# A change to a kernel

A Trainium2 kernel in raw Bass. Each change is traced through the code before it is run; then its result is given, and at the end why.

## The inputs

From the reference program:

~~~python
D_MODEL = 1024
BATCH = 1
SEQ = 256
DEPTH = 2
N_MIXERS = 2
N_A_LAYERS = (DEPTH + 1) // 2
N_B_LAYERS = DEPTH // 2
EPS = 1e-6
HG_HEADS = 6
HG_KDIM = 128
HG_VDIM = 128
HG_CHUNK = 64
HG_F = HG_HEADS * HG_KDIM
HG_V = HG_HEADS * HG_VDIM
MLA_HEADS = 6
MLA_Q_LORA = 384
MLA_KV_LORA = 256
MLA_NOPE = 128
MLA_ROPE = 64
MLA_QK = MLA_NOPE + MLA_ROPE
MLA_VDIM = 128
ROPE_THETA = 10000.0
Q_BLOCK = 128
MEM_LEN = 256
MEM_HEADS = 4
MEM_HDIM = 64
MEM_W = MEM_HEADS * MEM_HDIM
MIX_W = 768
OUT_W = MIX_W + MEM_W
HG_IN_W = 2 * HG_F + 2 * HG_V + MEM_W
MLA_IN_W = MLA_Q_LORA + MLA_KV_LORA + MLA_ROPE + MEM_W
D_FF = 2816
CONV_W = 3
DEPTH_2 = 1
CHUNK = 64
D_PLE = 256
D_CONV = 512
CONV_WIDTH = 31
N_HEADS_GLA = 4
D_GLA_K = 256
D_GLA_V = 512
HEAD_K = D_GLA_K // N_HEADS_GLA
HEAD_V = D_GLA_V // N_HEADS_GLA
GATE_RANK = 16
GATE_TAU = 16.0
D_MIX = D_CONV + D_GLA_V
D_IN = 2 * D_CONV + 2 * D_GLA_K + 2 * D_GLA_V + GATE_RANK
_drawn_inputs = setup_inputs
def setup_inputs(seed=0):
    out = dict(first_inputs(seed))
    for name, value in second_inputs(seed + 1).items():
        if name != "x":
            out[name + "_2"] = value
    return out
def setup_inputs(seed=0):
    import zlib
    import numpy as np
    out = dict(_drawn_inputs(seed))
    spreads = {}
    factors = {'mix_norm_g': 3.113,
     'mem_norm_g': 8.0,
     'mem_q_norm_g': 8.0,
     'mem_k_norm_g': 8.0,
     'conv_b': 2.706,
     'hg_out_norm_g': 4.366,
     'mla_qa_norm_g': 8.0,
     'mla_kva_norm_g': 8.0,
     'mla_q_norm_g': 8.0,
     'mla_k_norm_g': 8.0,
     'ffn1_norm_2': 3.646,
     'conv_b_2': 17.719,
     'conv_ln_g_2': 128.215,
     'conv_ln_b_2': 200.0,
     'gate_b_2': 5.132,
     'gla_norm_2': 31.392,
     'ffn2_norm_2': 27.147,
     'ple_norm_2': 200.0,
     'ffn_norm_g': 3.608,
     'mix_norm_2': 3.178,
     'gate_w_up_2': 2.836,
     'p_2': 4.297,
     'ple_w_gate_2': 6.14,
     'ple_w_proj_2': 4.305}
    for name, (base, spread) in spreads.items():
        noise = np.random.default_rng([zlib.crc32(name.encode()), seed]).standard_normal(out[name].shape)
        drawn = base * np.exp(spread * noise) if base else spread * noise
        out[name] = __import__('jax').numpy.asarray(drawn.astype(out[name].dtype))
    for name, factor in factors.items():
        out[name] = (out[name] * factor).astype(out[name].dtype)
    return out
~~~

## The kernel

This version passes the check below. Parts that the changes do not touch are left out, as marked.

~~~python
from contextlib import ExitStack
import numpy as np
import concourse.bass as bass
from concourse import mybir
F32 = mybir.dt.float32
F32R = mybir.dt.float32r
BF16 = mybir.dt.bfloat16
I32 = mybir.dt.int32
U8 = mybir.dt.uint8
ALU = mybir.AluOpType
ACT = mybir.ActivationFunctionType
AX = mybir.AxisListType.X
P = 128
S = 256
T = S // P
D = 1024
KT = D // P
EPS = 1e-6
UNIT = 3072
PIECE = UNIT // 3
NC3 = UNIT // KT
SLOTS = 3
D_FF = 2816
CH = D_FF // P
FFN_UNITS = CH + 1
HEADS = 6
HW = HEADS * P
MEM_HEADS, MEM_HD, MEM_W = 4, 64, 256
# ... lines 29 to 35 stand in the diff
U_F = 0
U_MEM0 = 2
U_Q = 4
U_I = 6
# ... lines 40 to 48 left out
U_FFN2 = U_FFN1 + FFN_UNITS
U_IN2 = U_FFN2 + FFN_UNITS
U_OUT2 = U_IN2 + 7
U_FFN3 = U_OUT2 + 3
U_PROJ = U_FFN3 + FFN_UNITS
# ... lines 54 to 72 left out
NM = MX + P
# ... lines 74 to 83 left out
class Count:
    def __init__(self, sem):
        self.sem, self.n, self.turn, self.per = sem, 0, None, 0
    def inc(self, ins):
        ins.then_inc(self.sem, 1)
        self.n += 1
        return self.n
    def at(self, n):
        return n if self.turn is None else self.turn * self.per + n
# ... lines 93 to 97 left out
def build(nc, stream, vectors, masks, x_in, mem_in, pos_in, ple_in, fin_in, out):
    with ExitStack() as ctx:
# ... lines 100 to 102 left out
        def sem(name):
            if name not in sems:
                sems[name] = ctx.enter_context(nc.semaphore(name))
            return sems[name]
        raw = sb("raw", [P, SLOTS, UNIT])
        w_hi = sb("w_hi", [P, SLOTS, UNIT], F32R)
        w_lo = sb("w_lo", [P, SLOTS, UNIT], F32R)
        x = sb("x", [P, T, D])
        h_both = sb("h_both", [P, KT, 2, S], F32R)
        h_hi, h_lo = h_both[:, :, 0, :], h_both[:, :, 1, :]
# ... lines 113 to 117 left out
        msk = sb("msk", [P, NM], U8)
        zero = sb("zero", [P, P], BF16)
        trig = sb("trig", [P, 2, T, HALF])
        small = sb("small", [P, 208])
        mk_flat = sb("mk_sq", [P, T * MEM_W])
        arena = sb("arena", [P, 9984])
        ps = ctx.enter_context(nc.psum_tensor("ps", [P, 8, 512], F32))
        def V(name, i=0, n=1):
            a, w = _cols[name]
            return vec[:, a + i:a + i + n]
# ... lines 128 to 140 left out
        sq_out, rb = A(7168, 4, 512), A(5632, S)
        NORM = small[:, 200:202]
# ... lines 143 to 161 left out
        C_FACTOR, Q_SCALE, K_SCALE = small[:, 160:164], small[:, 164:166], small[:, 166:168]
# ... lines 163 to 176 left out
        ga, gs, glu, cy = A(0, 4, S), A(1024, 4, S), A(2048, 4, S + TAPS - 1), A(3192, 4, S)
        gq, gk, glr = A(4216, 2, S), A(4728, 2, S), A(5240, S)
        gv, gr, la = A(5496, T, 512), A(6520, T, 512), A(7544, T, 256)
# ... lines 180 to 182 left out
        ep, en, ec, qd = [A(512 * i, 2, S) for i in range(4)]
        kd, ke = A(7544, 2, S), mk_sq
        qu, ku = gq, gk
        csq = A(2048, 4, S)
        q7, k7 = A(8056, 2, P), A(8312, 2, P)
        gA = [room(kflat, 512 * i, (4, P)) for i in range(2)]
# ... lines 189 to 196 left out
        rings = [sem(f"raw_loaded{i}") for i in range(SLOTS)]
        s_hi, s_lo, s_used = sem("hi_ready"), sem("lo_ready"), sem("unit_used")
        s_evac, s_chain = sem("unit_evacuated"), sem("dve_chain")
        FFNS = ((U_FFN0, "cw0"), (U_FFN1, "cw1"), (U_FFN2, None), (U_FFN3, None))
        UP0 = (0, CH, None, None)
        FFN_NORM = (1, 3, 4, 6)
# ... lines 203 to 215 left out
            return sem("half_free"), n if r is None else r * 6 + n
        def part_at(r, i, j):
            return parts(r, i, j) + 1
# ... lines 219 to 225 stand in the diff
        PROJ_BANKS = (4, 2, 1, 3)
# ... lines 227 to 240 stand in the diff
        def left(v, m):
            return v.rearrange("p h (b z m) -> p (h b) z m", z=2, m=m)[:, :, 0, :]
        block = ctx.enter_context(nc.Block())
        @block.sync
        def _(sp):
# ... lines 246 to 261 left out
            def turns(a, b):
                with sp.Fori(0, b - a) as i:
                    for s in range(SLOTS):
                        u = a * SLOTS + SLOTS + s
                        sp.wait_ge(s_lo, i * 9 + (3 * (u - SLOTS) + 3))
                        sp.dma_start(raw[:, s, :], stream[bass.ds(i * SLOTS + u, 1)].rearrange("a p n -> p (a n)"))\
                            .then_inc(rings[s], 16)
            def one(u):
                sp.wait_ge(s_lo, (u - SLOTS) * 3 + 3)
                sp.dma_start(raw[:, u % SLOTS, :], stream[SWAPPED.get(u, u)]).then_inc(rings[u % SLOTS], 16)
            at = 1
            for a, b in ((U_UQ // SLOTS, U_UKV // SLOTS + 1), (U_OUT2 // SLOTS, (U_OUT2 + 2) // SLOTS + 1)):
# ... lines 274 to 276 left out
                at = b
# ... lines 278 to 286 left out
        def _(pool):
            pool.memset(zero[:, :], 0.0).then_inc(sem("zero_set"), 1)
            pool.wait_ge(sem("memT_lo_done"), 2)
            pool.memset(A(4608, HEADS * S), 0.0).then_inc(sem("r_zero"), 1)
# ... lines 291 to 296 stand in the diff
        @block.tensor
        def _(pe):
            def pieces(u, end):
                return u * 3 + -(-end // PIECE)
            def three(o, lh, ll, rh, rl, start, stop):
                pe.matmul(o, lh, rh, start=start, stop=False, skip_group_check=True)
                pe.matmul(o, lh, rl, start=False, stop=False, skip_group_check=True)
                return pe.matmul(o, ll, rh, start=False, stop=stop, skip_group_check=True)
            def full(o, l, r, start=True, stop=True):
                return pe.matmul(o, l, r, start=start, stop=stop, skip_group_check=True)
            def rows(u, c0, n, banks, ah, al, kts=KT, width=NC3, col=0, norm=None, part=None):
                s = u % SLOTS
                for k in range(*(part or (0, kts))):
                    r = slice(k * width + c0, k * width + c0 + n)
                    if k == 0 or pieces(u, r.stop) > pieces(u, r.stop - width):
                        pe.wait_ge(s_lo, pieces(u, r.stop))
                    if norm is not None and k == 2:
                        turn_rest(norm)
                    if norm is not None:
                        pe.wait_ge(sem("hT_ready"), KT * norm + k + 1)
# ... lines 317 to 321 left out
            def cols(u, j, o, norm=None):
                s = u % SLOTS
                for k in range(KT):
                    r = slice(k * NC3 + j * P, k * NC3 + j * P + P)
                    if k == 0 or pieces(u, r.stop) > pieces(u, r.stop - NC3):
                        pe.wait_ge(s_lo, pieces(u, r.stop))
                    if norm is not None:
                        pe.wait_ge(sem("hT_ready"), KT * norm + k + 1)
                    m = three(o, w_hi[:, s, r], w_lo[:, s, r], h_hi[:, k, :], h_lo[:, k, :], k == 0, k == KT - 1)
                return m
            def norm(i):
                if i:
                    warm(WARM)
                for k in range(KT):
                    for t in range(T):
                        if k == 0:
                            pe.wait_ge(sem("factors_done"), T * EARLY.index(i) + t + 1)
                        m = full(ps[:, 4 + k // 2, (k % 2) * S + t * P:(k % 2) * S + (t + 1) * P],
                                 x[:, t, k * P:(k + 1) * P], diag[:, t, :])
                    if k % 2:
                        m.then_inc(sem("xT_ready"), 1)
            def kt_major(u, ah, al, ready, banks=(0, 1, 2, 3), norm=None, units=((0, 1, 2), (3, 4, 5), (6, 7)),
                         midway=None):
                def part(k, e, s, n, start, last):
# ... lines 346 to 375 left out
            def turn_rest(i):
                pe.wait_ge(sem("hT_ready"), KT * i + 4)
                turn(i, 2)
                turn(i, 3)
# ... lines 380 to 391 left out
            def spread(i):
                pe.wait_ge(sem("late_factors"), LATE.index(i) + 1)
                for t in range(T):
                    m = full(ps[:, 7, t * P:(t + 1) * P], NORM[:, t:t + 1].to_broadcast([P, P]), ident)
                m.then_inc(sem("rb_ready"), 1)
            def ffn(i):
                U0, n0 = FFNS[i][0], i * CH
# ... lines 399 to 435 left out
                        pe.wait_ge(sem("hT_ready"), KT * FFN_NORM[i] + k + 1)
# ... lines 437 to 572 left out
                        pe.wait_ge(sem("hT_ready"), k + 1)
# ... lines 574 to 669 left out
            def c_transposes(i0, i1):
                for i in range(i0, i1):
                    src = cq[:, :, i * P:(i + 1) * P] if i < 3 else ckv[:, :, (i - 3) * P:(i - 2) * P]
# ... lines 673 to 696 left out
            def head_S(h):
# ... lines 698 to 700 left out
                bank = ps[:, h % 2, :]
# ... lines 702 to 733 left out
            rows(U_UQ, 384, 384, (6, 0), y_hi, y_lo, 3, 768).then_inc(s_used, 1)
# ... lines 735 to 738 left out
            keys_values(2, (7, 1)).then_inc(s_used, 1)
            pe.wait_ge(s_evac, EV[U_UQ])
            head_S(0)
            pe.wait_ge(sem("k_sums"), 2)
            rows(R_UQ1, 0, 384, (6, 5), y_hi, y_lo, 3, 384).then_inc(s_used, 1)
            pe.wait_ge(s_evac, EV[R_UKV])
            head_T(1)
            for i in range(2, HEADS + 1):
# ... lines 747 to 749 left out
                if i == 2:
                    pe.wait_ge(s_evac, EV[R_UQ1])
# ... lines 752 to 769 left out
                    pe.wait_ge(sem("mla_e_done"), HEADS)
                if k == 4:
                    ma_transposes(1)
# ... lines 773 to 787 stand in the diff
                    pe.wait_ge(s_evac, EV[U_IN2 + 2])
                    for t in range(T):
                        m = full(ps[:, 7, t * 256:(t + 1) * 256], glr[:, t * P:(t + 1) * P], V("gup", 0, 256))
                    m.then_inc(sem("gate_ready"), 1)
            def conv(a, b):
                for n in range(a, b):
                    i, tap = PE_TAPS[n]
                    pe.wait_ge(sem("tap_ready"), n + 1)
                    o = ps[:, 5, (3 - i) * S:(4 - i) * S]
                    full(o, tapd[:, n % 7, :], glu[:, i, tap:tap + S], tap == 0,
                         tap == (TAPS if i == 3 else SHARED) - 1).then_inc(sem("tap_used"), 1)
            pe.wait_ge(sem("la_done"), 1)
            for f in range(2):
                for t in range(T):
                    m = full(ps[:, 6, f * S + t * P:f * S + (t + 1) * P], la[:, t, f * P:(f + 1) * P], tri)
            m.then_inc(sem("cum_ready"), 1)
            pe.wait_ge(sem("glu3_ready"), 1)
            def pair_scores(bank, lhs, rhs):
                for par in range(2):
                    r = slice(par * 64, par * 64 + 64)
                    for f in range(2):
                        for t in range(T):
                            tt = slice(t * P, (t + 1) * P)
# ... lines 811 to 836 stand in the diff
                for h in range(G_HEADS):
                    par, f = h % 2, h // 2
                    o, hs = ps[:, 6 + t, h * P:(h + 1) * P], slice(h * P, (h + 1) * P)
                    if t:
# ... lines 841 to 847 stand in the diff
                    for n, pair in enumerate((1, 0)):
                        pe.wait_ge(sem("go_done"), n + 1)
                        for h in (2 * pair, 2 * pair + 1):
                            for t in range(T):
# ... lines 852 to 857 stand in the diff
                        m = full(ps[:, 7, 0:S], ones, cy[:, i, :], i == 0, i == 3)
                    m.then_inc(sem("mean_ready"), 1)
                elif at == 2:
# ... lines 861 to 865 left out
                elif at == 3:
# ... lines 867 to 870 left out
                pe.wait_ge(sem("y_ready"), KT * 2 + at + 1)
# ... lines 872 to 874 left out
            for k in range(2):
                pe.wait_ge(s_lo, pieces(U_PROJ, (k + 1) * D))
# ... lines 877 to 883 left out
            m.then_inc(s_used, 1)
            pe.wait_ge(sem("hT_ready"), KT * 7 + KT)
# ... lines 886 to 890 left out
            for k in range(KT):
                pe.wait_ge(s_lo, pieces(U_GATE + k // 3, (k % 3) * D + D))
# ... lines 893 to 901 left out
        def _(act):
            evac = Count(s_evac)
            def copy(o, i, scale=1.0):
                return act.activation(o, i, ACT.Copy, scale=scale)
# ... lines 906 to 918 left out
            def split(u):
                for p in range(3):
                    hi(None, u, p)
            def unit(u, *moves):
                split(u + 2)
                evac_only(u, *moves)
            def evac_only(u, *moves):
                act.wait_ge(s_used, u + 1)
                for move in moves[:-1]:
                    move()
                evac.inc(moves[-1]())
            def norm_a(i, between=None):
                for b in range(4 if i else 2):
                    t, half = LAST[b] if i else (0, b)
                    r = slice(half * 512, half * 512 + 512)
                    if i:
                        act.wait_ge(sem("x_done"), 4 * (i - 1) + b + 1)
                    elif b == 0:
                        act.wait_ge(sem("x_loaded0"), 16)
                    c = 2 * t + half
                    act.activation(junk[:, t, r], x[:, t, r], ACT.Square, scale=D ** -0.5,
                                   accum_out=small[:, c:c + 1]).then_inc(sem("ss_done"), 1)
                if between:
                    hi(None, between, 2)
            def late_norm(i, gain):
                def square(n):
# ... lines 945 to 947 left out
                    act.activation(sq_out[:, n, :], x[:, t, half * 512:half * 512 + 512], ACT.Square, scale=D ** -0.5,
                                   accum_out=small[:, c:c + 1]).then_inc(sem("ss_done"), 1)
                def high(k):
                    act.wait_ge(sem("xT_ready"), 4 * i + k // 2 + 1)
                    copy(h_hi[:, k, :], ps[:, XT_BANK[k % 4], (k // 4) * S:(k // 4) * S + S], V(gain, k)).then_inc(sem("h_hi_done"), 1)
# ... lines 953 to 955 left out
                    high(k)
                square(2)
                square(3)
# ... lines 959 to 965 stand in the diff
                    if k == 4 and midway:
                        midway()
                    act.wait_ge(sem("xT_ready"), 4 * i + k // 2 + 1)
                    copy(h_hi[:, k, :], ps[:, 4 + k // 2, (k % 2) * S:(k % 2) * S + S], V(gain, k)).then_inc(sem("h_hi_done"), 1)
            def ffn(i):
                (U0, cw), n0 = FFNS[i], i * CH
                def at(r, n, per=3):
                    return n if r is None else r * per + n
                def body(r, j):
                    g = j % 3
                    if cw:
# ... lines 977 to 979 left out
                        if whole(r, i, j):
                            act.wait_ge(sem("up_ready"), at(r, n0 + j + 1))
# ... lines 982 to 984 left out
                        for z in range(2):
                            act.wait_ge(*product_done(r, i, j, z))
                            act.activation(cv[:, g, z * S:(z + 1) * S], tu[:, g, z * S:(z + 1) * S], ACT.Identity,
                                           scale=w(4 * z + 2), bias=w(4 * z + 3)).then_inc(sem("ev_done"), 1)
                        if r is not None or j < CH - 1:
                            hi(r, U0 + j + 2, 1)
                        act.wait_ge(sem("conv_done"), at(r, n0 + j + 1))
                        act.activation(sa[:, g, :], cv[:, g, 0:S], ACT.Silu).then_inc(sem("silu_done"), 1)
                    else:
                        both = whole(r, i, j)
                        if both:
                            act.wait_ge(sem("up_ready"), at(r, n0 + j + 1))
# ... lines 997 to 1002 left out
                        act.activation(sa[:, g, :], tu[:, g, 0:S], ACT.Silu).then_inc(sem("silu_done"), 1)
# ... lines 1004 to 1060 left out
            act.activation(memn[:, 0:4, :].rearrange("p a b -> p (a b)"), mem[:, 0, :], ACT.Square,
                           scale=D ** -0.5, accum_out=small[:, 6:7]).then_inc(sem("mss_done"), 1)
# ... lines 1063 to 1109 left out
            def tok(dst, b, n, a=0, col=0):
                return [lambda t=t: copy(dst[:, t, a:a + n], ps[:, b + t, col:col + n]) for t in range(T)]
            def normed(dst, banks, n):
                return [lambda t=t: copy(dst[:, t, 0:n], ps[:, banks[t], 0:n], NORM[:, t:t + 1]) for t in range(T)]
# ... lines 1114 to 1159 left out
            act.wait_ge(sem("late_factors"), LATE.index(2) + 1)
# ... lines 1161 to 1178 left out
            def query_sums(banks, g, junk_):
                def one(t, h):
                    i, a = q_stat(t, 2 * g + h), h * QK
                    return act.activation(junk_[2 * t + h], ps[:, banks[t], a:a + QK], ACT.Square,
                                          scale=Q_SCALE[:, t:t + 1], accum_out=small[:, i:i + 1])
# ... lines 1184 to 1204 left out
            def head_E(h):
# ... lines 1206 to 1210 left out
                for t, (o, a, b) in enumerate(((p[:, 0, :], 0, P), (v, P, 3 * P))):
                    f = q_factor(t, h)
                    m = act.activation(o, ps[:, h % 2, a:b], ACT.Exp, bias=small[:, 96 + c + t:97 + c + t],
                                       scale=small[:, f:f + 1], accum_out=small[:, 112 + c + t:113 + c + t])
# ... lines 1215 to 1232 left out
            act.wait_ge(s_evac, EV[U_UQ])
            head_T(0)
            hi(None, U_OUT1, 0)
            act.wait_ge(s_used, R_UKV + 1)
            evac.inc(keys_values(2, (7, 1)))
            head_E(0)
            act.wait_ge(s_evac, EV[R_UKV])
            act.wait_ge(s_used, R_UQ1 + 1)
# ... lines 1241 to 1264 left out
            late_norm(3, "ffn1")
            hi(None, U_OUT1 + 4, 1)
            hi(None, U_OUT1 + 4, 2)
            ffn(1)
            late_norm(4, "ffn2")
# ... lines 1270 to 1293 stand in the diff
            act.activation(g_abs, g_abs, ACT.Exp, scale=-1.0).then_inc(sem("ga2"), 1)
            act.wait_ge(sem("ga2"), 1)
            act.activation(g_abs, g_abs, ACT.Ln, bias=1.0).then_inc(sem("g_ln_done"), 1)
            def tap_diags(a, b):
                for n in range(a, b):
                    i, tap = PE_TAPS[n]
                    if n >= 7:
# ... lines 1301 to 1307 stand in the diff
            act.activation(ep, cum, ACT.Exp, scale=1.0 / 16)
# ... lines 1309 to 1329 stand in the diff
                    i = t * G_HEADS + h
# ... lines 1331 to 1343 stand in the diff
            for n, i in enumerate(GLA_ORDER[4:]):
                act.wait_ge(sem("yn_done"), n + 1)
                act.activation(csq[:, i, :], cy[:, i, :], ACT.Silu, scale=V("lng", i), bias=V("lnb", i)).then_inc(sem("cs_done"), 1)
                act.wait_ge(sem("cs_done"), n + 1)
                copy(y_hi[:, i, :], csq[:, i, :]).then_inc(sem("y_hi_done"), 1)
            split(U_OUT2 + 3)
            hi(None, U_OUT2 + 4, 0)
            late_norm(6, "ffn3")
            hi(None, U_OUT2 + 4, 1)
            hi(None, U_OUT2 + 4, 2)
            ffn(3)
            act.wait_ge(sem("pleT_ready"), 1)
            copy(y_hi[:, 3:5, :].rearrange("p a b -> p (a b)"), ps[:, 7, :]).then_inc(sem("ple_hi_done"), 1)
# ... lines 1357 to 1364 left out
            act.wait_ge(sem("late_factors"), LATE.index(7) + 1)
            def end_sigmoid(n):
                t, half = ENDS[n]
                act.wait_ge(sem("gate_sum"), n + 1)
                act.activation(sg[:, t, half * 512:half * 512 + 512], ps[:, GATE_BANKS[2 * t + half], :], ACT.Sigmoid,
                               scale=NORM[:, t:t + 1]).then_inc(sem("sg_done"), 1)
# ... lines 1371 to 1387 left out
        def _(dve):
            chain = Count(s_chain)
# ... lines 1390 to 1392 left out
            def lo(r, u, p):
                if u >= UNITS:
                    return
                n = 3 * u + p + 1
                dve.wait_ge(s_hi, n if r is None else r * 9 + n)
                s = u % SLOTS
                a = extent(u, p) if r is None else slice(p * PIECE, (p + 1) * PIECE)
                dve.tensor_tensor(w_lo[:, s, a], raw[:, s, a], w_hi[:, s, a], ALU.subtract).then_inc(s_lo, 1)
            def split(u):
                for p in range(3):
                    lo(None, u, p)
# ... lines 1404 to 1423 left out
            def norm_a(i, between=None):
# ... lines 1425 to 1441 left out
            def norm_b(i, gain, midway=None):
                for k in range(KT):
                    if k == 4 and midway:
                        midway()
                    dve.wait_ge(sem("h_hi_done"), 8 * i + 2 * (k // 2) + 2)
                    m = dve.scalar_tensor_tensor(h_lo[:, k, :], ps[:, 4 + k // 2, (k % 2) * S:(k % 2) * S + S],
                                                 V(gain, k), h_hi[:, k, :], ALU.mult, ALU.subtract)
                    m.then_inc(sem("hT_ready"), 1)
            def residual(i, u, parts, scale=1.0):
                for n in parts:
                    t, half = LAST[n]
                    r = slice(half * 512, half * 512 + 512)
                    if n < 3:
                        dve.wait_ge(sem("sum_ready"), 3 * i + n + 1)
                    else:
                        dve.wait_ge(s_used, u + 1)
                    dve.scalar_tensor_tensor(x[:, t, r], ps[:, 2 * t + half, :], scale, x[:, t, r],
                                             ALU.mult, ALU.add).then_inc(sem("x_done"), 1)
            def late_norm(i, gain, u, scale=1.0, piece=None):
                for k in range(KT):
                    if k in (0, 2):
                        residual(i - 1, u, (k, k + 1), scale)
                    if k == 0 and piece is not None:
                        lo(None, piece, 0)
                    dve.wait_ge(sem("h_hi_done"), 8 * i + k + 1)
                    m = dve.scalar_tensor_tensor(h_lo[:, k, :], ps[:, XT_BANK[k % 4], (k // 4) * S:(k // 4) * S + S],
                                                 V(gain, k), h_hi[:, k, :], ALU.mult, ALU.subtract)
                    m.then_inc(sem("hT_ready"), 1)
            def late_factors(i):
                dve.wait_ge(sem("ss_done"), 4 * i + 2)
                v = small[:, 192:196].rearrange("p (t h) -> p t h", h=2)
                link(dve.scalar_tensor_tensor(small[:, 196:198], v[:, :, 0], EPS, v[:, :, 1], ALU.add, ALU.add))
                rsqrt(NORM, None, 2, small[:, 196:198], small[:, 198:200], done=sem("late_factors"))
            def ffn(i):
                (U0, cw), n0 = FFNS[i], i * CH
                def at(r, n, per=3):
                    return n if r is None else r * per + n
                def body(r, j):
# ... lines 1480 to 1494 left out
                    if cw:
                        marks = []
                        for tap in (1, 0):
                            for z in range(2):
# ... lines 1499 to 1502 left out
                                if tap:
                                    dve.wait_ge(sem("ev_done"), at(r, 2 * (n0 + j) + z + 1, 6))
                                else:
                                    dve.wait_ge(s_chain, chain.at(marks[z]))
# ... lines 1507 to 1514 left out
                        dve.wait_ge(s_chain, chain.at(marks[2]))
# ... lines 1516 to 1521 left out
                    dve.wait_ge(sem("silu_done"), at(r, n0 + j + 1))
                    if r is None and j == CH - 1:
# ... lines 1524 to 1533 left out
                        lo(None, U0 + j + 2, 2)
                        return
                    dve.tensor_tensor(gg[:, g, :], sa[:, g, :], other, ALU.mult).then_inc(sem("gate_done"), 1)
                    lo(r, U0 + j + 2, 2)
                    dve.wait_ge(sem("g_hi_done"), at(r, n0 + j + 1))
                    dve.tensor_tensor(y_lo[:, g, :], gg[:, g, :], y_hi[:, g, :], ALU.subtract).then_inc(sem("g_lo_done"), 1)
                    lo(r, U0 + j + 3, 0)
# ... lines 1541 to 1547 stand in the diff
                    chain.enter(r, 9 if cw else 0)
                    for j in range(LOOP, LOOP + 3):
                        body(r, j)
# ... lines 1551 to 1559 stand in the diff
            def mem_keys(l):
                src = mk_tok[l]
                dve.wait_ge(s_evac, EV[(U_MEM0, U_MEM1)[l]])
                link(dve.tensor_tensor(mk_sq, src, src, ALU.mult))
                head_sums(mk_sq, 8, MEM_HD)
                rsqrt(*stat(8), scale=1.0 / MEM_HD)
                v = src.rearrange("p t (h w) -> p (t h) w", w=MEM_HD)
                dve.tensor_tensor(v, v, small[:, 72:80].unsqueeze(2).to_broadcast([P, 8, MEM_HD]), ALU.mult).then_inc(sem("mk_done"), 1)
            def ma_queries(l):
# ... lines 1569 to 1573 left out
                dve.tensor_tensor(v, v, small[:, 72:80].unsqueeze(2).to_broadcast([P, 8, MEM_HD]), ALU.mult).then_inc(sem("ma_q_done"), 1)
# ... lines 1575 to 1696 left out
            def place(l):
                m = 1 << l
                for half in range(2):
                    n = 2 * l + half
                    dve.wait_ge(sem("level_ready"), n + 1)
                    if l < LEVELS - 1:
                        dst = hA[:, 6 * half:6 * half + 6, :].rearrange("p a (b z m) -> p a b z m", z=2, m=m)[:, :, :, 1, :]
# ... lines 1704 to 1847 left out
            def head_S(h):
                dve.wait_ge(sem("mla_s_ready"), h + 1)
                c, f = 2 * (h % 2), q_factor(0, h) - h % 2
                bank = ps[:, h % 2, :].rearrange("p (a b) -> p a b", b=P)
# ... lines 1852 to 1875 left out
            for i in range(1, HEADS + 3):
# ... lines 1877 to 1890 left out
                if i == HEADS + 1:
                    lo(None, U_OUT1 + 1, 0)
            ma_maxima(1)
            lo(None, U_OUT1 + 1, 1)
            mem_attention(1)
            late_norm(3, "ffn1", U_OUT1 + 2, 1.0, U_OUT1 + 4)
            late_factors(3)
            lo(None, U_OUT1 + 4, 1)
            lo(None, U_OUT1 + 4, 2)
            ffn(1)
            late_norm(4, "ffn2", U_FFN1 + CH, 1.0, U_FFN2 + 1)
            late_factors(4)
# ... lines 1903 to 1915 stand in the diff
                    w, g_ = V("dw", i * TAPS + tap), glu[:, i, tap:tap + S]
                    if tap == TAPS - 1:
                        m = dve.tensor_scalar(cy[:, i, :], g_, w, V("db", i), ALU.mult, ALU.add)
                    else:
                        dve.wait_ge(s_chain, last[i])
                        m = dve.scalar_tensor_tensor(cy[:, i, :], g_, w, cy[:, i, :], ALU.mult, ALU.add)
                    last[i] = chain.inc(m)
# ... lines 1923 to 1948 stand in the diff
            split(U_IN2 + 6)
            dve.wait_ge(sem("gexp_done"), 1)
            gsc = G_K ** -0.5
            link(dve.scalar_tensor_tensor(qd, gq, gsc, ep, ALU.mult, ALU.mult))
            dve.scalar_tensor_tensor(qu, gq, gsc, en, ALU.mult, ALU.mult)
# ... lines 1954 to 1985 stand in the diff
                for t in range(T):
                    for h in (2 * pair, 2 * pair + 1):
                        i = 72 + t * G_HEADS + h
# ... lines 1989 to 2003 stand in the diff
            split(U_OUT2 + 2)
            dve.wait_ge(sem("var_ready"), 1)
            rsqrt(LN, ps[:, 7, S:S + 2], 2, small[:, 146:148], small[:, 148:150], done=sem("ln_factors"))
            dve.wait_ge(sem("ln_ready"), 1)
            for i in GLA_ORDER[4:]:
                dve.tensor_tensor(cy[:, i, :], cy[:, i, :], ps[:, 5, 0:S], ALU.mult).then_inc(sem("yn_done"), 1)
            for n, i in enumerate(GLA_ORDER[4:]):
                dve.wait_ge(sem("y_hi_done"), 16 + n + 1)
                dve.tensor_tensor(y_lo[:, i, :], csq[:, i, :], y_hi[:, i, :], ALU.subtract).then_inc(sem("y_ready"), 1)
            split(U_OUT2 + 3)
# ... lines 2014 to 2028 left out
            dve.wait_ge(s_evac, EV[U_PROJ])
            def end_sum(n):
# ... lines 2031 to 2033 left out
                dve.tensor_tensor(x[:, t, r], x[:, t, r], proj[:, t, r], ALU.add).then_inc(sem("x_done"), 1)
# ... lines 2035 to 2056 left out
def lay_out(i):
    def grid(w, cols=None):
# ... lines 2059 to 2062 left out
    def unit(*parts):
        flat = [p.reshape(P, -1) for p in parts]
        n = sum(p.shape[1] for p in flat)
        return np.concatenate(flat + [np.zeros((P, UNIT - n), np.float32)], axis=1)
    def model(w, a, b, w2=None, a2=0, b2=0):
        parts = [w[:, a:b]] + ([w2[:, a2:b2]] if w2 is not None else [])
        return unit(grid(np.concatenate(parts, axis=1), NC3))
# ... lines 2070 to 2110 left out
    def conv(layer):
        w, b = i["conv_w"][layer], i["conv_b"][layer]
        g = np.concatenate([w, b[None]], axis=0).reshape(4, 2, CH, P)
        return g.transpose(3, 2, 1, 0).reshape(P, CH * 8)
# ... lines 2115 to 2148 left out
    tok = lambda a: a.reshape(T, P, -1).transpose(1, 0, 2)
# ... lines 2150 to 2168 left out
~~~

## The check

Each version is built for the chip and then run in the instruction-level simulator with its race detector on. The run must end, and the outputs must be finite and agree with the reference within bounds. A version can fail by a data race, a semaphore race, a deadlock, NaN or inf, wrong values, a read of memory that it has not written, or a refusal by the build. The simulator fills memory that was never written with NaN and refuses most reads of bytes that still belong to an earlier tile.

## Change 1, to the kernel above

~~~diff
--- before.py
+++ after.py
@@ -29,7 +29,7 @@
 ROPE, HALF, QK = 64, 32, 192
 G_HEADS, G_K = 4, 64
 TAPS = 31
-SHARED = 13
+SHARED = 6
 CHUNK = 64
 WARM = 16
 LEVELS = 8
@@ -219,7 +219,7 @@
         def sum_at(r, i, j, z):
             n = 2 * parts(None, i, j) + z + 1
             return n if r is None else r * 6 + n
-        LATE, EARLY = (1, 2, 3, 4, 6, 7), (0, 5, 8)
+        LATE, EARLY = (1, 2, 3, 4, 5, 6, 7), (0, 8)
         LAST = ((0, 0), (1, 0), (0, 1), (1, 1))
         XT_BANK = (7, 5, 6, 0)
         GATE_BANKS = (5, 6, 7, 0)
@@ -227,14 +227,16 @@
         ENDS = ((0, 0), (0, 1), (1, 0), (1, 1))
         GLA_UNITS = ((6, 7), (4, 5, 3), (0, 1, 2))
         GLA_ORDER = [k for ks in GLA_UNITS for k in ks]
-        GT_BANK, K7_BANK = (6, 4), (4, 1)
+        GT_BANK, K7_BANK = (6, 4), (4, 6)
         LN = small[:, 144:146]
         YT_BANK = (4, 6, 7)
         HG_UNITS = [U_I, U_I + 1, U_MEM1, U_MEM1 + 1, U_G, U_G + 1]
         IN2_TILES = (U_IN2, U_IN2 + 1, U_IN2 + 3, U_IN2 + 4)
+        TILE_BANKS = ((4, 2), (3, 1), (0, 2), (3, 1))
+        SPREAD = (1, 3, 4, 5, 6)
         PE_TAPS = [(3, tap) for tap in range(TAPS)] + [(2, tap) for tap in range(SHARED)]
         PLAIN = [0, 1, 2, 3, 4, 5] + HG_UNITS + [U_MLA, U_MLA + 1, U_MLA + 2, U_UQ, U_UQ + 1, U_UKV] + \
-                list(range(U_IN2, U_IN2 + 7)) + [U_PROJ]
+                [U_IN2, U_IN2 + 1, U_IN2 + 2, U_IN2 + 3, U_IN2 + 5, U_IN2 + 6, U_PROJ]
         EV = {u: i + 1 for i, u in enumerate(PLAIN)}
         def right(v, m):
             return v.rearrange("p h (b z m) -> p (h b) z m", z=2, m=m)[:, :, 1, :]
@@ -291,6 +293,10 @@
             pool.wait_ge(sem("hg_o_ready"), T)
             pool.wait_ge(sem("ma_qT_ready"), 1)
             pool.dma_start(x[:, :, :], x_in).then_inc(sem("x_back"), 16)
+            pool.wait_ge(sem("late_factors"), LATE.index(3) + 1)
+            for par in range(2):
+                m = pool.memset(gA[par][CHUNK:P, :, 0:CHUNK], 0.0)
+            m.then_inc(sem("gA_clear"), 1)
             pool.wait_ge(sem("late_factors"), LATE.index(6) + 1)
             pool.dma_start(ple, ple_in).then_inc(sem("ple_loaded"), 16)
             pool.dma_start(fin, fin_in).then_inc(sem("fin_loaded"), 16)
@@ -773,15 +779,29 @@
             kt_major(U_OUT1, y_hi, y_lo, beside_heads, norm=3, midway=midway)
             ffn(1)
             ffn(2)
-            norm(5)
             for n, u in enumerate(IN2_TILES):
-                if n >= 2:
-                    pe.wait_ge(s_evac, EV[IN2_TILES[n - 2]])
-                for j in range(3):
-                    m = cols(u, j, ps[:, (n % 2) * 2 + j // 2, (j % 2) * S:(j % 2) * S + S],
-                             5 if n == j == 0 else None)
+                a, b = TILE_BANKS[n]
+                spots = [ps[:, a, 0:S], ps[:, a, S:2 * S], ps[:, b, 0:S]]
+                if n == 0:
+                    for k in range(KT):
+                        pe.wait_ge(s_lo, pieces(u, (k + 1) * NC3))
+                        if k == 2:
+                            turn_rest(5)
+                        pe.wait_ge(sem("hT_ready"), KT * 5 + k + 1)
+                        for j in range(3):
+                            r = slice(k * NC3 + j * P, k * NC3 + j * P + P)
+                            m = three(spots[j], w_hi[:, u % SLOTS, r], w_lo[:, u % SLOTS, r],
+                                      h_hi[:, k, :], h_lo[:, k, :], k == 0 and j != 1, k == KT - 1)
+                else:
+                    if n >= 2:
+                        pe.wait_ge(sem("in2_scaled"), n - 1)
+                    for j in range(3):
+                        m = cols(u, j, spots[j])
                 m.then_inc(s_used, 1)
+                if n == 0:
+                    spread(5)
                 if n == 1:
+                    pe.wait_ge(sem("in2_scaled"), 1)
                     rows(U_IN2 + 2, 0, 256, (4, 5), h_hi, h_lo)
                     cols(U_IN2 + 2, 2, ps[:, 6, 0:S]).then_inc(s_used, 1)
                 if n == 2:
@@ -811,26 +831,28 @@
                             m = full(ps[:, bank + par, (2 * f + t) * P:(2 * f + t + 1) * P],
                                      lhs[r, f, tt], rhs[r, f, tt])
                 return m
-            conv(0, 7)
-            pe.wait_ge(s_evac, EV[IN2_TILES[2]])
-            rows(U_IN2 + 5, 0, 384, (0, 1), h_hi, h_lo).then_inc(s_used, 1)
-            conv(7, 14)
+            pe.wait_ge(sem("in2_scaled"), 3)
+            rows(U_IN2 + 5, 0, 384, (0, 2), h_hi, h_lo).then_inc(s_used, 1)
+            conv(0, 3)
             pe.wait_ge(s_evac, EV[U_IN2 + 5])
+            pe.wait_ge(sem("in2_scaled"), 4)
             pe.wait_ge(sem("gla_in_done"), 1)
             pair_scores(0, kd, qd).then_inc(sem("g_s_ready"), 1)
             pair_scores(6, ku, qu).then_inc(sem("g_s_ready"), 1)
-            pe.wait_ge(s_evac, EV[IN2_TILES[3]])
-            rows(U_IN2 + 6, 0, 384, (2, 3), h_hi, h_lo).then_inc(s_used, 1)
-            conv(14, 21)
-            pe.wait_ge(s_evac, EV[U_IN2 + 6])
             pair_scores(2, ke, qd).then_inc(sem("g_s_ready"), 1)
+            conv(3, 7)
             pe.wait_ge(sem("gA_low"), 1)
+            rows(U_IN2 + 6, 0, 384, (0, 1), h_hi, h_lo, part=(0, 2))
+            pe.wait_ge(sem("gA_same"), 2)
+            pe.wait_ge(sem("k7_done"), 1)
             for par in range(2):
                 r = slice(par * 64, par * 64 + 64)
                 for f in range(2):
                     m = full(ps[:, K7_BANK[par], f * P:(f + 1) * P], k7[r, f, :], q7[r, f, :])
             m.then_inc(sem("g_s_ready"), 1)
-            conv(21, 28)
+            rows(U_IN2 + 6, 0, 384, (0, 1), h_hi, h_lo, part=(2, KT)).then_inc(s_used, 1)
+            conv(7, 13)
+            pe.wait_ge(s_evac, EV[U_IN2 + 6])
             pe.wait_ge(sem("gA_done"), 1)
             pe.wait_ge(sem("gO_done"), 1)
             for t in range(T):
@@ -841,7 +863,7 @@
                         full(o, gO[par][:, f, :], gv[:, 0, hs], True, False)
                     m = full(o, gA[par][:, 2 * f + t, :], gv[:, t, hs], t == 0, True)
                 m.then_inc(sem("g_o_ready"), 1)
-            conv(28, len(PE_TAPS))
+            conv(13, 26)
             def gla_y(k):
                 at = GLA_ORDER.index(k)
                 if at == 0:
@@ -852,6 +874,7 @@
                                 m = pe.transpose(ps[:, GT_BANK[pair], (h % 2) * S + t * P:(h % 2) * S + (t + 1) * P],
                                                  go[:, t, h * P:(h + 1) * P], ident)
                         m.then_inc(sem("yT_ready"), 1)
+                    conv(26, len(PE_TAPS))
                 elif at == 1:
                     pe.wait_ge(sem("cy_done"), 1)
                     for i in range(4):
@@ -959,7 +982,7 @@
                 for k in range(4, KT):
                     high(k)
             def spread(i):
-                act.wait_ge(sem("rb_ready"), FFN_NORM.index(i) + 1)
+                act.wait_ge(sem("rb_ready"), SPREAD.index(i) + 1)
                 copy(rb, ps[:, 7, 0:S]).then_inc(sem("rb_done"), 1)
             def norm_b(i, gain, midway=None):
                 for k in range(KT):
@@ -1270,24 +1293,24 @@
             hi(None, U_FFN2 + 1, 1)
             hi(None, U_FFN2 + 1, 2)
             ffn(2)
-            norm_a(5)
-            norm_b(5, "mix2")
+            late_norm(5, "mix2")
             hi(None, U_IN2 + 1, 1)
             hi(None, U_IN2 + 1, 2)
-            spots = [(ga, 0), (gs, 0), (ga, 1), (gs, 1), (ga, 2), (gs, 2), (ga, 3), (gs, 3),
-                     (gq, 0), (gq, 1), (gk, 0), (gk, 1)]
-            def spots_of(n):
-                def spot(j):
-                    dst, i = spots[3 * n + j]
-                    return act.activation(dst[:, i, :], ps[:, (n % 2) * 2 + j // 2, (j % 2) * S:(j % 2) * S + S],
-                                          ACT.Sigmoid if dst is gs else ACT.Copy)
-                return [lambda j=j: spot(j) for j in range(3)]
-            unit(U_IN2, *spots_of(0))
-            unit(U_IN2 + 1, *spots_of(1))
+            spread(5)
+            def sigmoids(n, *blocks):
+                act.wait_ge(sem("in2_scaled"), n + 1)
+                return [lambda i=i: act.activation(gs[:, i, :], gs[:, i, :], ACT.Sigmoid) for i in blocks]
+            split(U_IN2 + 2)
+            evac_only(U_IN2, *sigmoids(0, 0))
+            split(U_IN2 + 3)
+            evac_only(U_IN2 + 1, *sigmoids(1, 1, 2))
+            act.wait_ge(sem("late_factors"), LATE.index(5) + 1)
             unit(U_IN2 + 2,
-                 *[lambda t=t: act.activation(gr[:, t, 256:512], ps[:, 4 + t, 0:256], ACT.Silu) for t in range(T)],
+                 *[lambda t=t: act.activation(gr[:, t, 256:512], ps[:, 4 + t, 0:256], ACT.Silu, scale=NORM[:, t:t + 1])
+                   for t in range(T)],
                  lambda: copy(glr, ps[:, 6, 0:S]))
-            unit(U_IN2 + 3, *spots_of(2))
+            split(U_IN2 + 5)
+            evac_only(U_IN2 + 3, *sigmoids(2, 3))
             act.wait_ge(sem("gl_done"), 1)
             act.activation(g_abs, la, ACT.Abs).then_inc(sem("ga1"), 1)
             act.wait_ge(sem("ga1"), 1)
@@ -1301,7 +1324,7 @@
                         act.wait_ge(sem("tap_used"), n - 6)
                     copy(tapd[:, n % 7, :], ident, V("dw", i * TAPS + tap)).then_inc(sem("tap_ready"), 1)
             tap_diags(0, 7)
-            unit(U_IN2 + 4, *spots_of(3))
+            split(U_IN2 + 6)
             act.wait_ge(sem("cum_ready"), 1)
             copy(cum[:, :, :].rearrange("p a b -> p (a b)"), ps[:, 6, :]).then_inc(sem("cum_copied"), 1)
             act.wait_ge(sem("cum_copied"), 1)
@@ -1309,21 +1332,26 @@
             act.activation(en, cum, ACT.Exp, scale=-1.0 / 16).then_inc(sem("gexp_done"), 1)
             act.wait_ge(sem("ec_in_done"), 1)
             act.activation(ec, ec, ACT.Exp, scale=1.0 / 16).then_inc(sem("gexp_done"), 1)
-            tap_diags(7, 14)
-            unit(U_IN2 + 5, *tok(gv, 0, 384))
-            tap_diags(14, 21)
+            unit(U_IN2 + 5, *normed(gv, (0, 2), 384))
+            tap_diags(7, 10)
             act.wait_ge(sem("g_s_ready"), 1)
+            act.wait_ge(sem("gA_clear"), 1)
             for par in range(2):
-                m = copy(gA[par], ps[:, par, :].rearrange("p (a b) -> p a b", b=P))
+                low = ps[:, par, :].rearrange("p (a b) -> p a b", b=P)
+                copy(gA[par][0:CHUNK, :, :], low[0:CHUNK, :, :])
+                m = copy(gA[par][CHUNK:P, :, CHUNK:P], low[CHUNK:P, :, CHUNK:P])
             m.then_inc(sem("gA_low"), 1)
-            unit(U_IN2 + 6, *tok(gv, 2, P, 384),
-                 *[lambda t=t: act.activation(gr[:, t, 0:256], ps[:, 2 + t, P:384], ACT.Silu) for t in range(T)])
-            tap_diags(21, 28)
+            split(U_IN2 + 8)
             act.wait_ge(sem("g_s_ready"), 4)
             for par in range(2):
                 m = copy(gO[par], ps[:, K7_BANK[par], 0:S].rearrange("p (a b) -> p a b", b=P))
             m.then_inc(sem("gO_done"), 1)
-            tap_diags(28, 35)
+            tap_diags(10, 14)
+            evac_only(U_IN2 + 6,
+                      *[lambda t=t: copy(gv[:, t, 384:512], ps[:, t, 0:P], NORM[:, t:t + 1]) for t in range(T)],
+                      *[lambda t=t: act.activation(gr[:, t, 0:256], ps[:, t, P:384], ACT.Silu, scale=NORM[:, t:t + 1])
+                        for t in range(T)])
+            tap_diags(14, 20)
             for t in range(T):
                 act.wait_ge(sem("g_o_ready"), t + 1)
                 for h in range(G_HEADS):
@@ -1331,13 +1359,14 @@
                     m = act.activation(gosq[:, i, :], ps[:, 6 + t, h * P:(h + 1) * P], ACT.Square,
                                        accum_out=small[:, 174 + i:175 + i])
             m.then_inc(sem("go_squares"), 1)
-            tap_diags(35, len(PE_TAPS))
-            split(U_OUT2 + 2)
+            tap_diags(20, 33)
             for n, pair in enumerate((1, 0)):
                 act.wait_ge(sem("yT_ready"), 3 + n + 1)
                 for h in (2 * pair, 2 * pair + 1):
                     copy(y_hi[:, 4 + h, :], ps[:, GT_BANK[pair], (h % 2) * S:(h % 2) * S + S], V("glan", h))\
                         .then_inc(sem("y_hi_done"), 1)
+            tap_diags(33, len(PE_TAPS))
+            split(U_OUT2 + 2)
             for i in range(4):
                 act.wait_ge(sem("yc_done"), i + 1)
                 act.activation(csq[:, i, :], cy[:, i, :], ACT.Square).then_inc(sem("ysq_done"), 1)
@@ -1541,7 +1570,7 @@
                     if r is None and j == CH - 2:
                         lo(None, U0 + j + 3, 1)
                 lo(None, U0 + 2, 0)
-                dve.wait_ge(sem("rb_done"), i + 1)
+                dve.wait_ge(sem("rb_done"), SPREAD.index(FFN_NORM[i]) + 1)
                 for j in range(LOOP):
                     body(None, j)
                 with dve.Fori(0, LOOPS) as r:
@@ -1551,9 +1580,6 @@
                     chain.leave(LOOPS)
                 for j in range(LOOP + 3 * LOOPS, CH):
                     body(None, j)
-                if i == 2:
-                    residual(4, U0 + CH, range(4), 0.5)
-                    lo(None, U0 + CH + 2, 0)
             def head_sums(sq, groups, w):
                 v = sq.rearrange("p t (h w) -> p (t h) w", w=w)
                 link(dve.tensor_reduce(small[:, 0:groups], v, AX, ALU.add))
@@ -1903,13 +1929,14 @@
             lo(None, U_FFN2 + 1, 1)
             lo(None, U_FFN2 + 1, 2)
             ffn(2)
-            norm_a(5)
-            norm_b(5, "mix2")
+            late_norm(5, "mix2", U_FFN2 + CH, 0.5, U_IN2 + 1)
+            late_factors(5)
             lo(None, U_IN2 + 1, 1)
             lo(None, U_IN2 + 1, 2)
             link(dve.memset(glu[:, :, 0:TAPS - 1], 0.0))
             pad = TAPS - 1
             taps = [(i, tap) for tap in range(TAPS - 1, -1, -1) for i in range(3) if (i, tap) not in PE_TAPS]
+            taps.sort(key=lambda it: it[0] > 0 or it[1] < TAPS - 4)
             done, last = [0], {}
             def conv(n):
                 for i, tap in taps[done[0]:done[0] + n]:
@@ -1923,26 +1950,45 @@
                 done[0] += n
             def gated(i):
                 return dve.tensor_tensor(glu[:, i, pad:pad + S], ga[:, i, :], gs[:, i, :], ALU.mult)
+            spots = [(ga, 0), (gs, 0), (ga, 1), (gs, 1), (ga, 2), (gs, 2), (ga, 3), (gs, 3),
+                     (gq, 0), (gq, 1), (gk, 0), (gk, 1)]
+            def scaled(n):
+                dve.wait_ge(s_used, IN2_TILES[n] + 1)
+                a, b = TILE_BANKS[n]
+                for j, src in enumerate((ps[:, a, 0:S], ps[:, a, S:2 * S], ps[:, b, 0:S])):
+                    dst, i = spots[3 * n + j]
+                    m = dve.tensor_tensor(dst[:, i, :], src, rb, ALU.mult)
+                return m.then_inc(sem("in2_scaled"), 1)
             split(U_IN2 + 2)
+            dve.wait_ge(sem("rb_done"), SPREAD.index(5) + 1)
+            scaled(0)
+            split(U_IN2 + 3)
             dve.wait_ge(s_evac, EV[U_IN2])
-            gated(0)
-            split(U_IN2 + 3)
+            mark = chain.inc(gated(0))
+            scaled(1)
+            dve.wait_ge(s_chain, chain.at(mark))
+            conv(4)
+            split(U_IN2 + 4)
             dve.wait_ge(s_evac, EV[U_IN2 + 1])
             gated(1)
             link(gated(2))
-            conv(9)
-            split(U_IN2 + 4)
-            conv(19)
+            conv(22)
+            dve.wait_ge(sem("gate_ready"), 1)
+            for t in range(T):
+                m = dve.scalar_tensor_tensor(la[:, t, :], ps[:, 7, t * 256:(t + 1) * 256], NORM[:, t:t + 1],
+                                             V("gb", 0, 256), ALU.mult, ALU.add)
+            m.then_inc(sem("gl_done"), 1)
+            scaled(2)
             split(U_IN2 + 5)
             dve.wait_ge(s_evac, EV[U_IN2 + 3])
             gated(3).then_inc(sem("glu3_ready"), 1)
-            dve.wait_ge(sem("gate_ready"), 1)
-            dve.tensor_tensor(la, ps[:, 7, :].rearrange("p (a b) -> p a b", b=256),
-                                  V("gb", 0, 256).unsqueeze(1).to_broadcast([P, T, 256]), ALU.add).then_inc(sem("gl_done"), 1)
-            conv(11)
+            conv(3)
             dve.wait_ge(sem("g_ln_done"), 1)
             dve.scalar_tensor_tensor(la, la, 0.0, g_abs, ALU.min, ALU.subtract).then_inc(sem("la_done"), 1)
-            conv(13)
+            conv(3)
+            scaled(3)
+            dve.wait_ge(sem("in2_scaled"), 4)
+            conv(7)
             dve.wait_ge(sem("cum_copied"), 1)
             c8, e8 = [v.rearrange("p f (c s) -> p (f c) s", s=CHUNK) for v in (cum, ec)]
             dve.tensor_tensor(e8, c8[:, :, CHUNK - 1:CHUNK].to_broadcast([P, 8, CHUNK]), c8, ALU.subtract).then_inc(sem("ec_in_done"), 1)
@@ -1954,32 +2000,28 @@
             dve.tensor_tensor(kd, gk, en, ALU.mult)
             dve.wait_ge(sem("gexp_done"), 2)
             link(dve.tensor_tensor(ke, gk, ec, ALU.mult))
-            dve.tensor_tensor(ku, gk, ep, ALU.mult)
+            dve.tensor_tensor(ku, gk, ep, ALU.mult).then_inc(sem("gla_in_done"), 1)
             for f in range(2):
                 dve.tensor_scalar(k7[:, f, 0:CHUNK], ke[:, f, 0:CHUNK], ep[:, f, 127:128], None, ALU.mult)
                 dve.tensor_copy(k7[:, f, CHUNK:P], ke[:, f, CHUNK:P])
                 dve.tensor_copy(q7[:, f, 0:CHUNK], qd[:, f, P:P + CHUNK])
                 m = dve.tensor_scalar(q7[:, f, CHUNK:P], qd[:, f, P + CHUNK:S], ep[:, f, 191:192], None, ALU.mult)
-            m.then_inc(sem("gla_in_done"), 1)
+            m.then_inc(sem("k7_done"), 1)
             split(U_IN2 + 7)
-            conv(8)
-            split(U_IN2 + 8)
-            def three_d(b, n=4):
-                return ps[:, b, 0:n * P].rearrange("p (a b) -> p a b", b=P)
+            conv(2)
             dve.wait_ge(sem("gA_low"), 1)
             for n, (mask, bank) in enumerate(((MU, 6), (MX, 2))):
-                if n:
-                    conv(6)
-                    dve.wait_ge(s_chain, chain.at(low))
                 dve.wait_ge(sem("g_s_ready"), n + 2)
                 for par in range(2):
-                    low = chain.inc(dve.copy_predicated(gA[par], msk[:, mask:mask + P].unsqueeze(1).to_broadcast([P, 4, P]),
-                                                        three_d(bank + par)))
-            dve.wait_ge(s_chain, chain.at(chain.n))
-            for par in range(2):
-                m = dve.memset(gA[par][CHUNK:P, :, 0:CHUNK], 0.0)
+                    if n:
+                        dve.wait_ge(sem("gA_same"), 2)
+                    m = dve.copy_predicated(gA[par], msk[:, mask:mask + P].unsqueeze(1).to_broadcast([P, 4, P]),
+                                            ps[:, bank + par, :].rearrange("p (a b) -> p a b", b=P))
+                    if n == 0:
+                        m.then_inc(sem("gA_same"), 1)
             m.then_inc(sem("gA_done"), 1)
-            conv(len(taps) - done[0])
+            split(U_IN2 + 8)
+            conv(25)
             dve.wait_ge(sem("go_squares"), 1)
             rsqrt(small[:, 72:80], small[:, 174:182], 8, small[:, 24:32], small[:, 48:56], scale=1.0 / P)
             for pair in (1, 0):
@@ -1989,15 +2031,15 @@
                         m = dve.scalar_tensor_tensor(go[:, t, h * P:(h + 1) * P], ps[:, 6 + t, h * P:(h + 1) * P],
                                                      small[:, i:i + 1], gr[:, t, h * P:(h + 1) * P], ALU.mult, ALU.mult)
                 m.then_inc(sem("go_done"), 1)
-            dve.wait_ge(sem("tap_used"), len(PE_TAPS))
-            dve.tensor_scalar(cy[:, 3, :], ps[:, 5, 0:S], V("db", 3), None, ALU.add)
-            dve.wait_ge(s_chain, last[2])
-            chain.inc(dve.tensor_tensor(cy[:, 2, :], ps[:, 5, S:2 * S], cy[:, 2, :], ALU.add))
-            dve.wait_ge(s_chain, chain.at(chain.n))
-            dve.tensor_copy(small[:, 140:141], small[:, 72:73]).then_inc(sem("cy_done"), 1)
+            conv(4)
             for n, pair in enumerate((1, 0)):
                 for h in (2 * pair, 2 * pair + 1):
                     y_lo_from(4 + h, GT_BANK[pair], (h % 2) * S, V("glan", h), 12 + 2 * n + 2)
+            conv(len(taps) - done[0])
+            dve.wait_ge(sem("tap_used"), len(PE_TAPS))
+            chain.inc(dve.tensor_scalar(cy[:, 3, :], ps[:, 5, 0:S], V("db", 3), None, ALU.add))
+            dve.wait_ge(s_chain, chain.at(chain.n))
+            dve.tensor_tensor(cy[:, 2, :], ps[:, 5, S:2 * S], cy[:, 2, :], ALU.add).then_inc(sem("cy_done"), 1)
             dve.wait_ge(sem("mean_ready"), 1)
             for i in range(4):
                 dve.tensor_tensor(cy[:, i, :], cy[:, i, :], ps[:, 7, 0:S], ALU.subtract).then_inc(sem("yc_done"), 1)
~~~

### Trace

1. Inventory, in diff order.
- `SHARED` 13→6, so `PE_TAPS` holds 31+6=37.
- `LATE` gains 5 and `EARLY` loses it.
- `K7_BANK` (4,6); new `TILE_BANKS` and `SPREAD`; `PLAIN` drops `U_IN2 + 4`.
- Pool: memset of `gA[par][64:128,:,0:64]`, semaphore `gA_clear`.
- PE: `norm(5)` removed, tile 0 k-major in banks 4 and 2, `spread(5)` in bank 7, waits on `in2_scaled`, scores reordered, `U_IN2+6` rows in banks 0,1 in two parts, conv ranges 3/7/13/26/37.
- ACT: `late_norm(5)`, in-place sigmoids, NORM-scaled evacuations, partial gA copies, new `tap_diags` ranges.
- DVE: `late_norm`/`late_factors(5)`, `scaled(n)`, sorted taps, `k7_done`, `gA_same`, later `cy_done`.

2. Norm counters. `late_factors` waits `ss_done` 4i+2. Norm 0 gives 2 and each later one gives 4, so norm 5 needs 22 = 2+5·4. `residual(4, U_FFN2+CH, ..., 0.5)` keeps its arguments. `lo` of `U_IN2+1` piece 0 moves from the end of `ffn` to `late_norm`'s `piece`. `factors_done` now targets index 1 for norm 8, matching one fewer early norm. The first two turns for norm 5 would sit in omitted lines of PE's `ffn`; nothing can be claimed about them.

3. Tile 0 banks. Does bank 2 still hold the FFN sum? The first matmul waits `hT_ready` 41, and DVE runs `residual` for parts 0 and 1 (banks 0 and 2) before that k. XT banks are 7,5,6,0, disjoint from 4 and 2. At k=2 `turn_rest(5)` waits 44, which needs only turns 0 and 1: no cycle. Tile 1 (banks 3,1) comes after parts 2 and 3 were read.

4. Flags. Spots 0 and 1 share bank 4 and are open together. `k == 0 and j != 1` starts only spot 0. By the Trainium skill's PSUM page, that start clears the bank's bits, so spot 1's first matmul overwrites and later ones add. Bank 2 has its own start. Later tiles finish a group before the next start.

5. `spread(5)`. Bank 7 held transposes, but tile 0 ended behind `hT_ready` 48, so both readers are finished. `rb_ready` goes to 4, `rb_done` to 4; FFN 3 waits 5 through `SPREAD.index(6)+1`. The next bank 7 write, the gate product, waits `EV[U_IN2 + 2]`, which follows ACT's `rb` copy.

6. Tile reuse. `rows(U_IN2+2)` writes 4,5,6 after `in2_scaled` 1. Tile 2 (0,2) waits 1; tile 3 (3,1) waits 2, after `scaled(1)` read 3 and 1. `rows(U_IN2+5)` in 0,2 waits 3. Pair scores in 0,1 wait `EV[U_IN2 + 5]` and `in2_scaled` 4; those in 2,3 are covered by the same pair. Spots agree: tile 0 gives ga0,gs0,ga1; tile 1 gs1,ga2,gs2; tile 2 ga3,gs3,gq0. The sigmoid arguments 0 / 1,2 / 3 match.

7. Does `gv` overwrite `rb` while it is needed? `rb` is arena 5632..5888 and `gv` begins at 5496; `gv[:,0,0:384]` covers 5496..5880, a real overlap. `rb`'s last read is `scaled(3)`. PE lets unit 5 through at `in2_scaled` 3, so that wait is not enough. ACT, however, waits `ec_in_done` before writing `gv`, and DVE increments it after its own `dve.wait_ge(sem("in2_scaled"), 4)`. Ordered.

8. Other arena overlaps. `ep`/`en` cover ga and `ec`/`qd` cover gs; `gated(3)` precedes `la_done`, hence `cum_ready`. `sq_out` (7168..9216) overlaps `la` and k7, but norm 5's squares are complete before `late_factors(5)`.

9. Evacuation order on ACT: U_IN2, +1, +2, +3, +5, +6, as in `PLAIN`. Splits on ACT run 2,3,4,5,6,7,8, then U_OUT2+2; DVE runs the same sequence. Split 3 needs unit 0 used; split 8 needs unit 5 used, which PE issues before waiting for `gA_low`.

10. Tap ring, by hand. Diag n waits `tap_used` n−6. Diags 7..9 need 3, given by `conv(0, 3)`. Diags 10..13 need 7, given by `conv(3, 7)`, issued before the `gA_low` wait. `conv(7, 13)` needs `tap_ready` 13, available after `g_s_ready` 4. Diags 14..19 need 13. Diags 20..32 need 26: `conv(13, 26)` supplies it, its diag 25 needing only 19. Then `yT_ready` comes from transposes ahead of `conv(26, 37)`; diags 33..36 need 30, and conv reaches 33 without them. No cycle.

11. DVE taps: 31+31+25=87. The sort puts (0,30)..(0,27) first, exactly the `conv(4)` issued when only glu 0 exists; its `mark` is waited. Later order keeps tap 30 first for blocks 1 and 2, so `last[i]` exists. Calls total 4+22+3+3+7+2+25+4=70, remainder 17. `cy_done` sits on the cy2 add, after a chain wait covering cy3 and all taps.

12. Scores. K7 bank 6 is written after `gA_same` 2, when the masks have read bank 6; bank 4 was evacuated with unit 2. Output `ps[:, 6+t]` waits `gO_done`. Split rows: for k=2 the stop is 1152, pieces 2 against 1, so a `s_lo` wait is emitted. Banks 0,1 are free from `gA_low`. `gla_in_done` on `ku` follows kd, qd, qu and ke in DVE order; k7/q7 have `k7_done`.

13. gA zeros. The memset formerly came last; now pool clears first and ACT skips that quarter. Would MU or MX put values there? MU and MX are built in omitted lines; names and the `gA_same` label suggest same-chunk and cross-chunk masks, but no printed line proves it. ACT waits `gA_clear`. Pool's wait, `late_factors(3)`, follows the OUT1 residual, so MLA readers of `kflat` are done; whether FFN buffers touch `kflat` is not printed.

14. Scaling: feature-major tiles use `rb`; token-major gv, gr and la use `NORM[:, t:t+1]`, with glr scaled after its product. Each output is scaled once, and NORM is not rewritten until late norm 6.

15. Weighing. No printed line gives a race, cycle or wrong number. The riskiest new access is ACT's `gv` write over `rb`, closed by DVE's wait on `in2_scaled` 4 before `ec_in_done`. The residual risk is the mask content of the early-cleared quarter, which would show as wrong values. The forecast is that it passes.

Verdict before the run: it passes the check (chance of passing: 75 in 100).

### Result

The version passed the check. It also gave the right result on a Trainium2 chip.

## Why change 1 passed

A near version failed with a data race:

~~~text
RaceCondition: Single-core race (core 0)
READ(arena) without proper synchronization with prior op WRITE(arena) which is DVE instruction #1373, but this READ is only synchronized with DVE instructions through #1369.
Prior Instruction I-10628 : DVE TensorTensor wait:S[unit_evacuated]>=19 out=[dt.float32@arena_set+2078:[[9984, 128], [1, 256]]] in=[dt.float32@arena_set:[[9984, 128], [1, 256]], dt.float32@arena_set+1024:[[9984, 128], [1, 256]]] op=AluOpType.mult 
[cut]
~~~

From that version to this one:

~~~diff
--- before.py
+++ after.py
@@ -1965,6 +1965,7 @@
             split(U_IN2 + 3)
             dve.wait_ge(s_evac, EV[U_IN2])
-            gated(0)
+            mark = chain.inc(gated(0))
             scaled(1)
+            dve.wait_ge(s_chain, chain.at(mark))
             conv(4)
             split(U_IN2 + 4)
~~~

The easiest place to break is the early `conv(4)` on DVE. After the sort, its four taps are (0, 30) down to (0, 27), and all read block 0 of `glu`, which `gated(0)` has just written on the same engine. The first tap takes the `tensor_scalar` branch, which has no wait of its own. Only `mark = chain.inc(gated(0))` with `dve.wait_ge(s_chain, chain.at(mark))` orders the read.

The near version lacks these two statements. Its message names a DVE multiply writing `arena_set+2078`, which is 2048 + 30, the data part of `glu` block 0, from inputs at 0 (`ga`) and 1024 (`gs`). That is `gated(0)`. The reader is cut from the message; it is likely the first tap.

The deciding rule is the message's: the read must be synchronized with DVE #1373, and it reached only #1369. The Trainium skill's VectorE page agrees that the DRAIN does not make a same-engine read-after-write safe. It also measured that one intervening DVE op removes the stale read, and the three multiplies of `scaled(1)` lie between, so harm on the chip from the near version is not shown (not run).

Blocks 1 and 2 are first read in `conv(22)`, after `link(gated(2))`; before the change their first read, in `conv(9)`, also came after `link(gated(2))`.

The trace in hindsight. The forecast was right. Step 11 decided it: it found that the sort puts (0, 30) to (0, 27) first, matched them to `conv(4)`, and named `mark` as waited. It did not say that the first tap has no other wait. Step 13 rested on left-out lines for the MU and MX masks and for the FFN buffers against `kflat`, and step 2 left PE's first two turns open. The right result in the check leaves no sign of a fault in any of them for this version.

To carry over. When a consumer on the same DVE queue is moved closer to its producer, find the wait that covers the first read, above all where the first operation of a chain takes a branch without one.
